# A change to a kernel

A Trainium2 kernel in Tile. Each change is traced through the code before it is run; then its result is given, and at the end why.

## The inputs

From the reference program:

~~~python
D_MODEL = 1024
BATCH = 1
SEQ = 512
DEPTH = 1
HEAD_DIM = 64
RMS_EPS = 1e-6
NEG_INF = -1e30
ATTN_SCALE = HEAD_DIM ** -0.5
POOL_WIDTH = 512
POOL_GROUPS = 4
POOL_GROUP_DIM = POOL_WIDTH // POOL_GROUPS
POOL_WINDOWS = (2, 4, 8, 16)
SWA_Q_HEADS = 8
SWA_KV_HEADS = 2
SWA_GROUP = SWA_Q_HEADS // SWA_KV_HEADS
SWA_WINDOW = 128
SWA_BLOCK = 128
SWA_WIDTH = SWA_Q_HEADS * HEAD_DIM
SWA_KV_WIDTH = SWA_KV_HEADS * HEAD_DIM
MOBA_HEADS = 8
MOBA_BLOCK = 256
MOBA_TOPK = 3
MOBA_Q_CHUNK = 64
MOBA_WIDTH = MOBA_HEADS * HEAD_DIM
N_BRANCH = 3
IN_SIZES = (POOL_WIDTH, POOL_WIDTH,
            SWA_WIDTH, SWA_KV_WIDTH, SWA_KV_WIDTH, SWA_WIDTH,
            MOBA_WIDTH, MOBA_WIDTH, MOBA_WIDTH, MOBA_WIDTH,
            N_BRANCH * D_MODEL)
IN_WIDTH = sum(IN_SIZES)
kernel_name = "hybrid_pool_swa_moba_gated_merge"
_drawn_inputs = setup_inputs
def setup_inputs(seed: int = 0) -> dict:
    key = jax.random.key(seed)
    ks = jax.random.split(key, 11)
    nrm = jax.random.normal
    x = nrm(ks[0], (BATCH, SEQ, D_MODEL), jnp.float32)
    norm_g = 1.0 + 0.05 * nrm(ks[1], (DEPTH, D_MODEL), jnp.float32)
    w_in = nrm(ks[2], (DEPTH, D_MODEL, IN_WIDTH), jnp.float32) * D_MODEL ** -0.5
    pool_w = nrm(ks[3], (DEPTH, POOL_GROUPS, POOL_GROUP_DIM, POOL_GROUP_DIM), jnp.float32) * POOL_GROUP_DIM ** -0.5
    pool_scale = 1.0 + 0.1 * nrm(ks[4], (DEPTH, POOL_WIDTH), jnp.float32)
    sink_logits = 0.5 * nrm(ks[5], (DEPTH, SWA_Q_HEADS), jnp.float32)
    w_proj_a = nrm(ks[6], (DEPTH, POOL_WIDTH, D_MODEL), jnp.float32) * POOL_WIDTH ** -0.5
    w_proj_b = nrm(ks[7], (DEPTH, SWA_WIDTH, D_MODEL), jnp.float32) * SWA_WIDTH ** -0.5
    w_proj_c = nrm(ks[8], (DEPTH, MOBA_WIDTH, D_MODEL), jnp.float32) * MOBA_WIDTH ** -0.5
    w_out = nrm(ks[9], (DEPTH, D_MODEL, D_MODEL), jnp.float32) * D_MODEL ** -0.5
    final_norm_g = 1.0 + 0.05 * nrm(ks[10], (D_MODEL,), jnp.float32)
    return {"x": x, "norm_g": norm_g, "w_in": w_in, "pool_w": pool_w, "pool_scale": pool_scale,
            "sink_logits": sink_logits, "w_proj_a": w_proj_a, "w_proj_b": w_proj_b,
            "w_proj_c": w_proj_c, "w_out": w_out, "final_norm_g": final_norm_g}
def setup_inputs(seed=0):
    import zlib
    import numpy as np
    out = dict(_drawn_inputs(seed))
    spreads = {}
    factors = {'sink_logits': 26.121}
    for name, (base, spread) in spreads.items():
        noise = np.random.default_rng([zlib.crc32(name.encode()), seed]).standard_normal(out[name].shape)
        drawn = base * np.exp(spread * noise) if base else spread * noise
        out[name] = __import__('jax').numpy.asarray(drawn.astype(out[name].dtype))
    for name, factor in factors.items():
        out[name] = (out[name] * factor).astype(out[name].dtype)
    return out
~~~

## The kernel

This version passes the check below.

~~~python
from contextlib import ExitStack
import concourse.bass as bass
import concourse.tile as tile
from concourse import mybir
from concourse._compat import with_exitstack
from concourse.masks import make_identity
F32 = mybir.dt.float32
F32R = mybir.dt.float32r
I32 = mybir.dt.int32
AF = mybir.ActivationFunctionType
OP = mybir.AluOpType
P = 128
D = 1024
S = 512
KT = D // P
NT = S // P
HD = 64
NEG = -1e30
BIG = 3e38
EPS = 1e-6
SCALE = HD ** -0.5
WINDOWS = (2, 4, 8, 16)
WIDTHS = (("ax", 512), ("az", 512), ("bq", 512), ("bk", 128), ("bv", 128), ("bz", 512),
          ("cq", 512), ("ck", 512), ("cv", 512), ("cz", 512), ("ga", D), ("gb", D), ("gc", D))
UNITS = ([("cq", i) for i in range(4)] + [("ck", 0), ("ck", 1)] + [("cv", i) for i in range(4)]
         + [("ck", 2), ("ck", 3), ("bk", 0), ("bv", 0)] + [(n, i) for n in ("bq", "ax") for i in range(4)])
PAIRS = [(n, p) for n in ("az", "bz", "cz") for p in range(2)]
LEAD = 2
EARLY = 10
START, STEP = 57, 13
ON_SCALAR = (range(4,12))
SCORE, NORM = (0, 1, 6, 6), 10
TURN_C, TURN_B = (15, 17, 21), (18, 21)
WEIGH = (27, 29)
VTURN, MIX = 12, 22
TAIL = 3
ORDER = (0, 4, 1, 5, 2, 6, 3, 7)
AFTER = 283
SUMS = (118,128,138,148)
def weight_blocks():
    names = list(UNITS) + [(n, 2 * p + f) for n, p in PAIRS for f in range(2)]
    for kind in ("ga", "gb", "gc", "pab", "pc", "wo"):
        names += [(kind, j) for j in range(KT)]
    return [(name, 512 if name[0] == "pc" else 1024) for name in names]
def weight_items():
    def seven(n, p, between=()):
        a, s13, s24, d = (((n, x, p), c) for x, c in (("A", 1024), ("S13", 1024), ("S24", 1024), ("D", 512)))
        return [a, s13, *between, s24, d]
    items = [(u, 1024) for u in UNITS]
    for n, p in PAIRS:
        items += seven(n, p)
    order = [(n, p) for n in "abc" for p in range(4)]
    proj = [(("p" + n, p), 1024) for n, p in order]
    for m, (n, p) in enumerate(order):
        items += seven("g" + n, p, proj[m - LEAD:m - LEAD + 1] if m >= LEAD else ())
    return items + proj[len(proj) - LEAD:] + [(("wo", j), 1024) for j in range(KT)]
@with_exitstack
def trunk(ctx: ExitStack, tc: tile.TileContext, a, out: bass.AP):
    nc = tc.nc
    pool = ctx.enter_context(tc.tile_pool(name="sb", bufs=1))
    psum = ctx.enter_context(tc.tile_pool(name="ps", bufs=2, space=bass.MemoryType.PSUM))
    dram = ctx.enter_context(tc.tile_pool(name="dr", bufs=1, space=bass.MemoryType.DRAM))
    def const(name, shape, dt=F32):
        return pool.tile(shape, dt, name=name, tag=name, bufs=1)
    def t2(dt, name):
        return pool.tile([P, S], dt, name=name, tag="t2", bufs=4)
    def unit(dt, name, shape=(2, S)):
        return pool.tile([P, *shape], dt, name=name, tag="u", bufs=30)
    def halves(dt, name):
        u = unit(dt, name)
        return u[:, 0, :], u[:, 1, :]
    def bank(tag, name):
        return psum.tile([P, 512], F32, name=name, tag=tag, bufs=2)
    row = {name: n for n, (name, _) in enumerate(weight_blocks())}
    items = weight_items()
    index = {name: n for n, (name, _) in enumerate(items)}
    raw_w, w_hi, w_lo = {}, {}, {}
    done = {"load": 0, "split": 0}
    def raw_tile(n):
        raw_w[n] = pool.tile([P, 1024], F32, name=f"wr{n}", tag="wr", bufs=7)
        return raw_w[n]
    def load(m):
        (kind, *part, i), cols = items[m]
        t = raw_tile(m)
        if kind in ("pa", "pb", "pc"):
            r = row["pc" if kind == "pc" else "pab", 2 * i]
            c = slice(512, 1024) if kind == "pb" else slice(0, 512)
            nc.sync.dma_start(t.rearrange("p (b c) -> p b c", b=2),
                              a["w"][r:r + 2, :, c].rearrange("b p c -> p b c"))
            return
        if not part:
            nc.sync.dma_start(t[:, :cols], a["w"][row[kind, i]][:, :cols])
            return
        f1 = row[kind, 2 * i]
        if part == ["A"]:
            nc.sync.dma_start(t, a["w"][f1])
        elif part == ["S24"]:
            nc.sync.dma_start(t, a["w"][f1])
            nc.gpsimd.dma_start(t[:, 512:], a["w"][f1][:, :512], accum_op=OP.add)
            s1 = raw_w[index[kind, "S13", i]][:, 512:]
            for half in range(2):
                nc.gpsimd.dma_start(t[:, half * 512:(half + 1) * 512], s1, accum_op=OP.add)
        elif part == ["D"]:
            nc.sync.dma_start(t[:, :512], a["w"][f1 + 1][:, 512:])
        else:
            nc.sync.dma_start(t.rearrange("p (b c) -> p b c", b=2),
                              a["w"][f1:f1 + 2, :, :512].rearrange("b p c -> p b c"))
            nc.gpsimd.dma_start(t, a["w"][f1 + 1], accum_op=OP.add)
    def load_upto(n):
        while done["load"] <= min(n, len(items) - 1):
            load(done["load"])
            done["load"] += 1
    def parts_of(n):
        w_hi[n] = pool.tile([P, 1024], F32R, name=f"wh{n}", tag="wh", bufs=4)
        w_lo[n] = pool.tile([P, 1024], F32R, name=f"wl{n}", tag="wl", bufs=4)
    def split_cols(n, c):
        nc.scalar.copy(w_hi[n][:, c], raw_w[n][:, c])
        (nc.gpsimd if 4 <= n < 8 else nc.vector).tensor_sub(w_lo[n][:, c], raw_w[n][:, c], w_hi[n][:, c].bitcast(F32))
    def split_upto(n):
        while done["split"] <= min(n, len(items) - 1):
            m = done["split"]
            load_upto(m)
            parts_of(m)
            split_cols(m, slice(0, items[m][1]))
            done["split"] += 1
            load_upto(m + (6 if m > 16 else 4))
    def weights(name, ahead=3):
        n = index[name]
        split_upto(n + ahead)
        return w_hi[n], w_lo[n]
    def split(src, name):
        hi, lo = halves(F32R, name)
        nc.scalar.copy(hi, src)
        nc.vector.tensor_sub(lo, src, hi.bitcast(F32))
        return hi, lo
    def mm3(ps, lh, ll, rh, rl, start, stop, more=False):
        nc.tensor.matmul(ps, lh, rh, start=start, stop=False, skip_group_check=more)
        nc.tensor.matmul(ps, lh, rl, start=False, stop=False, skip_group_check=more)
        nc.tensor.matmul(ps, ll, rh, start=False, stop=stop, skip_group_check=more)
    opening = ctx.enter_context(ExitStack())
    opening.enter_context(tc.manual_schedule())
    one = const("one", [P, 1])
    nc.vector.memset(one, 1.0)
    nc.scalar.sqrt(one, one)
    zero = const("zero", [P, P])
    nc.vector.memset(zero, 0.0)
    warm = bank("T", "ps_warm")
    for n in range(2):
        nc.tensor.matmul(warm, zero, zero[:, 0:1].to_broadcast([P, 512]), start=True, stop=True)
    g_sb = const("g_sb", [P, KT])
    nc.scalar.dma_start(g_sb, a["norm_g"])
    xT = [h for k in range(0, KT, 2) for h in halves(F32, f"xT{k}")]
    for n in range(2):
        raw_tile(n)
    for k in range(KT):
        nc.sync.dma_start(xT[k], a["xT"][:, k, :])
        if k % 2 == 0:
            c = slice(k * P, (k + 2) * P)
            for n in range(2):
                nc.sync.dma_start(raw_w[n][:, c], a["w"][n][:, c])
    done["load"] = 2
    load_upto(3)
    xn = [unit(F32, f"xn{t}", (D,)) for t in range(NT)]
    for t in range(NT):
        nc.sync.dma_start(xn[t], a["x"][t * P:(t + 1) * P, :])
    sink_sb = const("sink_sb", [P, 8])
    nc.gpsimd.dma_start(sink_sb, bass.AP(tensor=a["sink"].tensor, offset=a["sink"].offset, ap=[[0, P], [1, 8]]))
    psc_sb = const("psc_sb", [P, 4])
    nc.gpsimd.dma_start(psc_sb, a["pool_scale"])
    ident = const("ident", [P, P])
    make_identity(nc, ident)
    mask_c = const("mask_c", [P, 512])
    nc.gpsimd.memset(mask_c, 0.0)
    nc.gpsimd.affine_select(out=mask_c[:, 384:], in_=mask_c[:, 384:], compare_op=OP.is_ge, fill=NEG,
                            base=0, pattern=[[-1, P]], channel_multiplier=1)
    mask_s = const("mask_s", [P, 256])
    nc.gpsimd.memset(mask_s, 0.0)
    nc.gpsimd.affine_select(out=mask_s[:, :P], in_=mask_s[:, :P], compare_op=OP.is_gt, fill=NEG,
                            base=0, pattern=[[1, P]], channel_multiplier=-1)
    nc.gpsimd.affine_select(out=mask_s[:, P:], in_=mask_s[:, P:], compare_op=OP.is_ge, fill=NEG,
                            base=0, pattern=[[-1, P]], channel_multiplier=1)
    count = const("count", [P, 16], I32)
    nc.gpsimd.iota(count, pattern=[[1, 16]], base=1, channel_multiplier=0)
    inv_count = const("inv_count", [P, 16])
    nsink = const("nsink", [P, 8])
    xg = []
    for n in range(2):
        parts_of(n)
    first = [bank("big", f"acc{n}") for n in range(2)]
    for k in range(KT):
        hi, lo = halves(F32R, f"xg{k}")
        nc.scalar.activation(hi, xT[k], AF.Copy, scale=g_sb[:, k:k + 1])
        nc.vector.scalar_tensor_tensor(lo, xT[k], g_sb[:, k:k + 1], hi.bitcast(F32),
                                       op0=OP.mult, op1=OP.subtract)
        xg.append((hi, lo))
        if k % 2 == 0:
            for n in range(2):
                split_cols(n, slice(k * P, (k + 2) * P))
        for n in range(2):
            c = slice(k * P, (k + 1) * P)
            mm3(first[n], w_hi[n][:, c], w_lo[n][:, c], hi, lo, k == 0, k == KT - 1)
    nc.vector.tensor_copy(inv_count, count)
    nc.vector.reciprocal(inv_count, inv_count)
    nc.vector.tensor_scalar_mul(nsink, sink_sb, -1.0)
    done["split"] = 2
    small = const("small", [P, 32])
    rstd = const("rstd", [P, NT])
    nscale = const("nscale", [P, NT])
    rstd_bc = const("rstd_bc", [P, S])
    hT, hpair = {}, {}
    def square(t):
        junk = pool.tile([P, 1280], F32, name=f"junk{t}", tag="p", bufs=2)
        nc.scalar.activation(junk[:, :D], xn[t], AF.Square, accum_out=small[:, t:t + 1])
    def norm_rows():
        nc.vector.tensor_scalar(small[:, 4:8], small[:, 0:4], 0.25 / D, 0.25 * EPS, op0=OP.mult, op1=OP.add)
        v, y, z = small[:, 4:8], small[:, 8:12], small[:, 12:16]
        nc.scalar.sqrt(y, v)
        nc.vector.reciprocal(z, y)
        nc.vector.tensor_mul(z, z, v)
        nc.vector.tensor_add(z, z, y)
        nc.vector.reciprocal(rstd, z)
        nc.vector.tensor_scalar_mul(nscale, rstd, -SCALE)
    def norm_bcast():
        ps = bank("T", "ps_bc")
        for t in range(NT):
            nc.tensor.transpose(ps[:, t * P:(t + 1) * P], rstd[:, t:t + 1].to_broadcast([P, P]), ident)
        nc.scalar.copy(rstd_bc, ps)
    def normed(k):
        tmp = t2(F32, f"ht{k}")
        nc.vector.scalar_tensor_tensor(tmp, xT[k], g_sb[:, k:k + 1], rstd_bc, op0=OP.mult, op1=OP.mult)
        i, x = k % 4, k // 4
        if x == 0:
            hpair[i] = unit(F32R, f"hh{i}"), unit(F32R, f"hl{i}")
        hi, lo = (u[:, x, :] for u in hpair[i])
        nc.scalar.copy(hi, tmp)
        hT[k] = hi, lo, tmp
    def normed_rest(k):
        hi, lo, tmp = hT[k]
        nc.vector.tensor_sub(lo, tmp, hi.bitcast(F32))
        hT[k] = hi, lo
    parts, full, both, away = {}, {}, {}, {}
    pw = []
    vt = {}
    def aside(kind, p):
        if (kind, p) not in away:
            away[kind, p] = dram.tile([P, 2, S], F32, name=f"dr{kind}{p}", tag=f"dr{kind}{p}")
        return away[kind, p]
    def back(kind):
        for p in range(2):
            both[kind, p] = unit(F32, f"{kind}{p}")
            nc.sync.dma_start(both[kind, p], away[kind, p])
    def evacuate(u, ps):
        kind, i = u
        if kind == "ck" and UNITS.index(u) < EARLY:
            scaled = t2(F32, f"{kind}{i}s")
            nc.vector.tensor_mul(scaled, ps, rstd_bc)
            ps = scaled
        if kind in ("cq", "ck", "bq", "bk"):
            hi, lo = split(ps, f"{kind}{i}")
            top, low = slice(0, HD), slice(HD, P)
            if kind[1] == "q":
                two = parts[u] = unit(F32R, f"{kind}{i}two")
                moves = ((two, top, 0, hi, top), (two, low, 0, lo, top),
                         (two, low, 1, hi, low), (two, top, 1, lo, low))
            else:
                his, los = parts[u] = unit(F32R, f"{kind}{i}his"), unit(F32R, f"{kind}{i}los")
                moves = [(two, to, side, src, of) for two, src in ((his, hi), (los, lo))
                         for to, side, of in ((top, 0, top), (low, 0, top), (low, 1, low), (top, 1, low))]
            for two, to, side, src, of in moves:
                nc.sync.dma_start(two[to, side, :].bitcast(F32), src[of, :].bitcast(F32))
        else:
            full[u] = t2(F32, f"{kind}{i}")
            nc.scalar.copy(full[u], ps)
            if kind == "ax":
                pool_windows(i)
    def keep_v(t, ps):
        p3 = ps.rearrange("p (h d) -> p h d", h=8)
        vt[t] = unit(F32R, f"v{t}", (8, 2, HD))
        hi, lo = vt[t][:, :, 0, :], vt[t][:, :, 1, :]
        nc.scalar.activation(hi, p3, AF.Copy, scale=rstd[:, t:t + 1])
        nc.vector.scalar_tensor_tensor(lo, p3, rstd[:, t:t + 1], hi.bitcast(F32), op0=OP.mult, op1=OP.subtract)
    def turn_v(u):
        src = full.pop(u)
        ps = bank("T", "ps_v8")
        for t in range(NT):
            nc.tensor.transpose(ps[:, t * P:(t + 1) * P], src[:, t * P:(t + 1) * P], ident)
        p4 = ps.rearrange("p (t h d) -> p t h d", t=NT, h=2)
        vt["b"] = unit(F32R, "vb", (NT, 2, 2, HD))
        for n in range(2):
            hi, lo = vt["b"][:, :, n, 0, :], vt["b"][:, :, n, 1, :]
            nc.scalar.copy(hi, p4[:, :, n, :])
            nc.vector.tensor_sub(lo, p4[:, :, n, :], hi.bitcast(F32))
    def pool_windows(i):
        w = WINDOWS[i]
        x = full.pop(("ax", i))
        cur, n = x, 1
        while n < w:
            nxt = t2(F32, f"xs{i}_{n}")
            nc.gpsimd.tensor_copy(nxt[:, :n], cur[:, :n])
            nc.vector.tensor_add(nxt[:, n:], cur[:, n:], cur[:, :S - n])
            cur, n = nxt, 2 * n
        pooled = t2(F32, f"pooled{i}")
        nc.vector.scalar_tensor_tensor(pooled, cur, 1.0 / w, x, op0=OP.mult, op1=OP.subtract)
        e = w - 1
        nc.vector.tensor_mul(pooled[:, :e], cur[:, :e], inv_count[:, :e])
        nc.vector.tensor_sub(pooled[:, :e], pooled[:, :e], x[:, :e])
        parts["pooled", i] = split(pooled, f"po{i}")
    def pool_weights():
        pw_raw = t2(F32, "pw_raw")
        nc.gpsimd.dma_start(pw_raw, a["pool_w"])
        pw.extend(split(pw_raw, "pw"))
    def pool_mix(i):
        ps = bank("PV", f"ps_mix{i}")
        c = slice(i * P, (i + 1) * P)
        mm3(ps, pw[0][:, c], pw[1][:, c], *parts["pooled", i], True, True)
        o = t2(F32, f"oa{i}")
        nc.scalar.activation(o, ps, AF.Copy, scale=psc_sb[:, i:i + 1])
        nc.sync.dma_start(aside("oa", i // 2)[:, i % 2, :], o)
    heads, exps = {}, []
    class Head:
        pass
    def head(s):
        if s not in heads:
            h = heads[s] = Head()
            h.moba = s < 8
            n = s if h.moba else s - 8
            h.block, h.par = divmod(n, 2)
            h.rows = slice(h.par * HD, (h.par + 1) * HD)
            h.sink = h.block + 4 * h.par
            h.v = (lambda j: vt[j][:, n, :, :]) if h.moba else (lambda j: vt["b"][:, j, h.par, :, :])
            h.q = parts["cq" if h.moba else "bq", h.block]
            h.k = parts[("ck", h.block) if h.moba else ("bk", 0)]
            h.p = pool.tile([P, 1280], F32, name=f"p{s}", tag="p", bufs=2)
            h.st = pool.tile([P, 16], F32, name=f"st{s}", tag="st", bufs=4)
            h.pt, h.o = {}, None
        return heads[s]
    def place(h, i):
        if h.moba:
            return 64 * i * (i + 1), (i + 1) * P, 0
        return 256 * i, P if i == 0 else 256, max(0, i - 1) * P
    def score(s, i):
        h = head(s)
        at, n, k0 = place(h, i)
        wide = max(n, 192)
        ps = bank("S", f"ps_s{s}_{i}")
        qc, kc = slice(i * P, (i + 1) * P), slice(k0, k0 + wide)
        nc.tensor.matmul(ps[:, :wide], h.q[:, h.par, qc], h.k[0][:, h.par, kc], start=True, stop=False)
        nc.tensor.matmul(ps[:, :wide], h.q[:, h.par, qc], h.k[1][:, h.par, kc], start=False, stop=True)
        dst = h.p[:, at:at + n]
        if h.moba:
            mask, scale, least = mask_c[:, 512 - n:], nscale[:, i:i + 1], BIG
        else:
            mask, scale, least = mask_s[:, 256 - n:], -SCALE, nsink[:, h.sink:h.sink + 1]
        nc.vector.tensor_tensor_reduce(out=dst, in0=ps[:, :n], in1=mask, scale=scale, scalar=least,
                                       op0=OP.add, op1=OP.min, accum_out=h.st[:, i:i + 1])
        exps.append(nc.scalar.activation(dst, dst, AF.Exp, bias=h.st[:, i:i + 1], scale=-1.0,
                                         accum_out=h.st[:, 4 + i:5 + i]))
        if i == NT - 1 and not h.moba:
            exps[-1] = nc.scalar.activation(h.st[:, 8:12], h.st[:, 0:4], AF.Exp, bias=sink_sb[:, h.sink:h.sink + 1])
    def normalise(s):
        h = head(s)
        if not h.moba:
            nc.vector.tensor_add(h.st[:, 4:8], h.st[:, 4:8], h.st[:, 8:12])
        nc.vector.reciprocal(h.st[:, 12:16], h.st[:, 4:8])
        for i in range(NT):
            at, n, _ = place(h, i)
            dst = h.p[:, at:at + n]
            if s in ON_SCALAR:
                nc.scalar.activation(dst, dst, AF.Copy, scale=h.st[:, 12 + i:13 + i])
            else:
                nc.vector.tensor_scalar_mul(dst, dst, h.st[:, 12 + i:13 + i])
    def turn(s, b):
        h = head(s)
        if h.moba:
            cells = ([(0, i) for i in range(4)], [(1, i) for i in range(1, 4)],
                     [(2, 2), (2, 3), None, (3, 3)])[b]
        else:
            cells = ([(0, 0), (0, 1), (2, 2), (2, 3)], [(1, 1), (1, 2), None, (3, 3)])[b]
        ps = bank("T", f"ps_t{s}_{b}")
        x, gap = 0, None
        for cell in cells:
            if cell is None:
                gap = x
                x += 64
                continue
            j, i = cell
            at, n, k0 = place(h, i)
            off = at + j * P - k0
            nc.tensor.transpose(ps[:, x:x + P], h.p[:, off:off + P], ident)
            x += P
        hi, lo = halves(F32R, f"pt{s}_{b}")
        if gap is None:
            spans = [slice(0, x)]
        else:
            spans = [slice(0, gap), slice(gap + 64, x)]
            for t in (hi, lo):
                nc.gpsimd.memset(t[:, gap:gap + 64].bitcast(F32), 0.0)
        for c in spans:
            nc.scalar.copy(hi[:, c], ps[:, c])
            nc.vector.tensor_sub(lo[:, c], ps[:, c], hi[:, c].bitcast(F32))
        h.pt[b] = hi, lo
    def weigh(s, half):
        h = head(s)
        if h.moba:
            steps = [(0, 0, 0, 512, 0), (1, 1, 0, 384, 128), (2, 2, 0, 256, 256), (2, 3, 256, 192, 320)]
        else:
            steps = [(0, 0, 0, 256, 0), (0, 2, 256, 256, 256), (1, 1, 0, 256, 128), (1, 3, 256, 192, 320)]
        if h.o is None:
            h.o = bank("PV", f"ps_o{s}")
        for n in (0, 1) if half == 0 else (2, 3):
            b, j, x, w, q0 = steps[n]
            v = h.v(j)
            for e in range(2):
                nc.tensor.matmul(h.o[:, q0:q0 + w], v, h.pt[b][e][:, x:x + w],
                                 start=n == 0 and e == 0, stop=n == 3 and e == 1)
        if half == 1:
            kind = "oc" if h.moba else "ob"
            both_parts = t2(F32, f"op{s}")
            nc.scalar.copy(both_parts, h.o)
            o = aside(kind, h.block // 2)[h.rows, h.block % 2, :]
            nc.sync.dma_start(o, both_parts[:HD, :])
            nc.gpsimd.dma_start(o, both_parts[HD:, :], accum_op=OP.add)
    sums = {}
    def sums_ready(i):
        r = unit(F32, f"r{i}")
        s4 = unit(F32, f"s4{i}", (4, 256))
        nc.vector.tensor_add(r, *(u.bitcast(F32) for u in hpair[i]))
        b11, b21 = r[:, 0, :256], r[:, 1, :256]
        nc.vector.tensor_sub(s4[:, 0:2, :], r[:, 0, :].rearrange("p (a c) -> p a c", a=2), r[:, :, 256:])
        nc.vector.tensor_sub(s4[:, 2, :], s4[:, 1, :], b11)
        nc.vector.tensor_add(s4[:, 3, :], s4[:, 2, :], b21)
        hi, lo = unit(F32R, f"Th{i}", (4, 256)), unit(F32R, f"Tl{i}", (4, 256))
        nc.scalar.copy(hi, s4)
        nc.vector.tensor_sub(lo, s4, hi.bitcast(F32))
        sums[i] = hi, lo
    def rows_part(k0, c):
        return [(hT[k][0][:, c], hT[k][1][:, c]) for k in range(k0, k0 + 4)]
    def seven(n, p, dst, tags, between=None, function=None):
        sn = unit(F32, f"sn{n}{p}", (4, 256))
        left, right = slice(0, 256), slice(256, 512)
        pa, pb, pd = (bank(tag, f"ps_{x}{n}{p}") for tag, x in zip(tags, "abd"))
        def product(ps, part, half, h, start):
            wh, wl = weights((n, part, p))
            for i in range(4):
                c = slice(half * 512 + i * P, half * 512 + (i + 1) * P)
                mm3(ps[:, left], wh[:, c], wl[:, c], *h[i], start and i == 0, i == 3, not start)
                if i % 2 == 1:
                    tick()
            return ps[:, left]
        def total(q):
            return [(sums[i][0][:, q, :], sums[i][1][:, q, :]) for i in range(4)]
        nc.scalar.copy(sn[:, 0, :], product(pa, "A", 0, rows_part(0, left), True))
        nc.scalar.copy(sn[:, 3, :], product(pd, "S13", 0, total(1), True))
        c11 = product(pb, "A", 1, rows_part(4, left), True)
        nc.vector.tensor_add(dst[:, 0, left], c11, sn[:, 0, :])
        if between:
            between(0)
        nc.scalar.copy(sn[:, 1, :], product(pa, "S24", 0, total(2), False))
        if function:
            function(dst[:, 0, left], dst[:, 0, left])
        c21 = product(pd, "D", 0, total(3), False)
        nc.vector.tensor_sub(dst[:, 1, left], c21, sn[:, 1, :])
        nc.scalar.copy(sn[:, 2, :], product(pa, "S13", 1, total(0), False))
        nc.vector.tensor_sub(dst[:, 1, right], sn[:, 3, :], sn[:, 2, :])
        if between:
            between(1)
        c12 = product(pa, "S24", 1, rows_part(4, right), False)
        if function:
            function(dst[:, 1, :], dst[:, 1, :])
            function(dst[:, 0, right], c12, (n, p) == ("gc", 3))
        else:
            nc.scalar.copy(dst[:, 0, right], c12)
    todo = {}
    def at(chunk, f, *args):
        todo.setdefault(chunk, []).append((f, args))
    chunk_of = {u: KT * n for n, u in enumerate(UNITS)}
    for n, c in ((2, 15), (3, 16), (4, 22), (5, 28), (6, 34), (7, 40), (8, 49), (9, 57), (10, 65), (11, 73)):
        at(c, split_upto, n)
    for n, c in ((0, 17), (1, 18)):
        at(c, evacuate, UNITS[n], first[n])
    for t, c in enumerate((19, 21, 23, 25)):
        at(c, square, t)
    at(27, norm_rows)
    at(32, norm_bcast)
    for n, k in enumerate(ORDER):
        at(32 + 3 + 5 * n, normed, k)
        at(32 + 5 + 5 * n, normed_rest, k)
    at(chunk_of["ax", 0], pool_weights)
    for u in UNITS:
        if u[0] == "bv":
            at(chunk_of[u] + VTURN, turn_v, u)
        if u[0] == "ax":
            at(chunk_of[u] + MIX, pool_mix, u[1])
    for s in range(16):
        c = START + STEP * s
        for i, d in enumerate(SCORE):
            at(c + d, score, s, i)
        at(c + NORM, normalise, s)
        for b, d in enumerate(TURN_C if s < 8 else TURN_B):
            at(c + d, turn, s, b)
        for half, d in enumerate(WEIGH):
            at(c + d, weigh, s, half)
    for i2, c in enumerate(SUMS):
        at(c, sums_ready, i2)
    chunk = 15
    def tick():
        nonlocal chunk
        for f, args in todo.pop(chunk, ()):
            f(*args)
        chunk += 1
    tick()
    for n, u in enumerate(UNITS[2:], 2):
        if n == 6:
            opening.close()
        src = xg if n < EARLY else hT
        wh, wl = weights(u, 0 if n < EARLY else 2)
        if u[0] == "cv":
            if u[1] == 0:
                vb = [bank(("big", "PV")[t // 2], f"acc_v{t}") for t in range(NT)]
            for m in range(8):
                k, t = 2 * u[1] + m // 4, m % 4
                tc_, c = slice(t * P, (t + 1) * P), slice(m // 4 * 512, (m // 4 + 1) * 512)
                mm3(vb[t], src[k][0][:, tc_], src[k][1][:, tc_], wh[:, c], wl[:, c], k == 0, k == KT - 1)
                if k == KT - 1:
                    keep_v(t, vb[t])
                tick()
            continue
        ps = bank("big" if n >= 6 else "PV" if n < 4 else "S", f"acc_{u[0]}{u[1]}")
        for m in range(KT):
            k = m if n < EARLY else ORDER[m]
            c = slice(k * P, (k + 1) * P)
            mm3(ps, wh[:, c], wl[:, c], src[k][0], src[k][1], m == 0, m == KT - 1)
            if m == KT - 1:
                evacuate(u, ps)
            tick()
    for n, p in PAIRS:
        z = unit(F32, f"{n}{p}")
        seven(n, p, z, ("big", "PV", "big"))
        nc.sync.dma_start(aside(n, p), z)
    y, merged, ms = {}, {}, {}
    def gated(n):
        with tc.issue_after(exps[-1].ins):
            for p in range(2):
                z = both[n + "z", p]
                nc.scalar.activation(z, z, AF.Silu)
        for i in range(4):
            o, z = (both[kind, i // 2][:, i % 2, :] for kind in ("o" + n, n + "z"))
            nc.vector.tensor_mul(o, o, z)
            y[n, i] = split(o, f"y{n}{i}")
    def sigmoid(out_, in_, last=False):
        ins = nc.scalar.activation(out_, in_, AF.Sigmoid)
        if last:
            with tc.issue_after(ins.ins):
                nc.scalar.sqrt(one, one)
    def project(n, p, sig, f):
        wh, wl = weights(("p" + n, p))
        if n == "a" and f == 0:
            ms[p] = unit(F32, f"m{p}")
        j, m = 2 * p + f, ms[p][:, f, :]
        ps = bank("T", f"ps_p{n}{j}")
        for i in range(4):
            c = slice(f * 512 + i * P, f * 512 + (i + 1) * P)
            mm3(ps, wh[:, c], wl[:, c], *y[n, i], i == 0, i == 3)
            tick()
        if n == "a":
            nc.vector.tensor_mul(m, ps, sig[:, f, :])
        else:
            t = t2(F32, f"t{n}{j}")
            nc.vector.tensor_mul(t, ps, sig[:, f, :])
            nc.vector.tensor_add(m, m, t)
        if n == "c":
            merged[j] = split(m, f"mg{j}")
    def sigmoids():
        with tc.issue_after(exps[-1].ins):
            for sig in early:
                sigmoid(sig, sig)
    early = []
    at(AFTER - 10, back, "az")
    at(AFTER - 10, back, "oa")
    at(AFTER, gated, "a")
    at(AFTER, sigmoids)
    waiting = []
    def between(f):
        if len(waiting) > LEAD:
            project(*waiting[0], f)
            if f == 1:
                n, p, _ = waiting.pop(0)
                if p == 0 and n != "c":
                    back("ob" if n == "a" else "oc")
                    back("bz" if n == "a" else "cz")
                if p == 1 and n != "c":
                    gated("b" if n == "a" else "c")
    for m, (n, p) in enumerate((n, p) for n in "abc" for p in range(4)):
        sig = unit(F32, f"sig{n}{p}")
        if m < LEAD - 1:
            early.append(sig)
        waiting.append((n, p, sig))
        seven("g" + n, p, sig, ("big", "PV", "big" if m < LEAD else "S"), between, None if m < LEAD - 1 else sigmoid)
    while waiting:
        n, p, sig = waiting.pop(0)
        for f in range(2):
            project(n, p, sig, f)
    assert not todo, sorted(todo)
    acc = [unit(F32, f"acc{t}", (D,)) for t in range(NT)]
    for t in range(NT):
        nc.gpsimd.dma_start(acc[t], a["x"][t * P:(t + 1) * P, :])
    fg_sb = halves(F32, "fg")
    for n in range(2):
        nc.gpsimd.dma_start(fg_sb[n], bass.AP(tensor=a["fg"].tensor, offset=a["fg"].offset + n * 512,
                                              ap=[[0, P], [1, 512]]))
    last = list(range(KT - TAIL, KT))
    accs, wo = {}, {}
    prod = {}
    def tail_mm(t, hf, js, lo=0, hi=512):
        tc_, c = slice(t * P, (t + 1) * P), slice(hf * 512 + lo, hf * 512 + hi)
        new = (t, hf, lo) not in accs
        if new:
            accs[t, hf, lo] = bank({0: "S", 1: "PV", 2: "T", 3: "big"}[t] if lo == 0 else "S", f"ps_z{t}{hf}{lo}")
        for n, j in enumerate(js):
            mm3(accs[t, hf, lo][:, :hi - lo], merged[j][0][:, tc_], merged[j][1][:, tc_],
                wo[j][0][:, c], wo[j][1][:, c], new and n == 0, j == (last[0] - 1 if (t, hf) == (3, 1) and j < last[0] else KT - 1))
    for j in range(KT - TAIL):
        wo[j] = weights(("wo", j))
        for t in range(NT):
            for hf in range(2):
                tail_mm(t, hf, [j])
    c31 = slice(512, 1024)
    nc.vector.tensor_add(acc[3][:, c31], acc[3][:, c31], accs.pop((3, 1, 0)))
    for j in last:
        wo[j] = weights(("wo", j))
    ss = const("ss", [P, 48])
    def col(t, n):
        return ss[:, 12 * t + n:12 * t + n + 1]
    def tail_sum(t, hf, part, lo=0, hi=512):
        c = slice(hf * 512 + lo, hf * 512 + hi)
        add = nc.vector.tensor_add(acc[t][:, c], acc[t][:, c], accs[t, hf, lo][:, :hi - lo])
        junk = pool.tile([P, 1280], F32, name=f"sq{t}{part}", tag="p", bufs=2)
        nc.scalar.activation(junk[:, lo:hi], acc[t][:, c], AF.Square, accum_out=col(t, part))
        v = nc.vector.tensor_scalar(col(t, 3 + part), col(t, part), 0.25 / D, 0.25 * EPS if part == 0 else
                                    col(t, 2 + part), op0=OP.mult, op1=OP.add)
        return add, v
    def tail_mul(t, hf, eng, lo=0, hi=512):
        if not prod.get((t, 0)):
            prod[t, 0], prod[t, 1] = halves(F32, f"yo{t}")
        eng.tensor_mul(prod[t, hf][:, lo:hi], acc[t][:, hf * 512 + lo:hf * 512 + hi], fg_sb[hf][:, lo:hi])
    def tail_factor(t, part):
        v, y, z, r = col(t, 3 + part), col(t, 6), col(t, 7), col(t, 8)
        nc.scalar.sqrt(y, v)
        nc.vector.reciprocal(z, y)
        nc.vector.scalar_tensor_tensor(z, z, v, y, op0=OP.mult, op1=OP.add)
        nc.vector.reciprocal(r, z)
    def tail_store(t):
        rows = slice(t * P, (t + 1) * P)
        nc.vector.tensor_scalar_mul(prod[t, 1], prod[t, 1], col(t, 8))
        nc.scalar.activation(prod[t, 0], prod[t, 0], AF.Copy, scale=col(t, 8))
        for hf in (1, 0):
            nc.sync.dma_start(out[rows, hf * 512:(hf + 1) * 512], prod[t, hf])
    for t, hf in ((0, 0), (0, 1), (1, 0), (1, 1)):
        tail_mm(t, hf, last[:-1])
    for t, hf in ((0, 0), (0, 1), (1, 0), (1, 1)):
        tail_mm(t, hf, last[-1:])
        tail_sum(t, hf, hf)
        tail_mul(t, hf, nc.vector if t == 1 else nc.gpsimd)
    tail_mm(2, 0, last)
    tail_sum(2, 0, 0)
    tail_mul(2, 0, nc.gpsimd)
    tail_factor(0, 1)
    tail_factor(1, 1)
    tail_store(0)
    tail_mm(2, 1, last)
    tail_sum(2, 1, 1)
    tail_mul(2, 1, nc.gpsimd)
    tail_store(1)
    tail_factor(2, 1)
    tail_mm(3, 0, last)
    tail_sum(3, 0, 0)
    tail_mm(3, 1, last, 0, 256)
    tail_sum(3, 1, 1, 0, 256)
    tail_mm(3, 1, last, 256, 512)
    add, v = tail_sum(3, 1, 2, 256, 512)
    tail_store(2)
    tail_mul(3, 0, nc.gpsimd)
    with tc.issue_after(add.ins):
        tail_mul(3, 1, nc.vector, 0, 256)
    with tc.issue_after(v.ins):
        tail_mul(3, 1, nc.vector, 256, 512)
    tail_factor(3, 2)
    tail_store(3)
def _layout(x, norm_g, w_in, pool_w, pool_scale, sink_logits, w_proj_a, w_proj_b, w_proj_c, w_out,
            final_norm_g):
    import numpy as np
    f = lambda v: np.asarray(v)
    x, w_in, w_out = f(x)[0], f(w_in)[0], f(w_out)[0]
    cols, o = {}, 0
    for n, width in WIDTHS:
        cols[n] = w_in[:, o:o + width]
        o += width
    def pairs(v, axis):
        s = list(v.shape)
        s[axis:axis + 1] = [2, 4, HD]
        return np.swapaxes(v.reshape(s), axis, axis + 1).reshape(v.shape)
    cols["bq"], cols["bz"] = pairs(cols["bq"], 1), pairs(cols["bz"], 1)
    proj = {"a": f(w_proj_a)[0], "b": pairs(f(w_proj_b)[0], 0), "c": f(w_proj_c)[0]}
    def block(w, j):
        k = w.shape[0] // P
        return w[:, j * P:(j + 1) * P].reshape(k, P, P).transpose(1, 0, 2).reshape(P, k * P)
    blocks = weight_blocks()
    w = np.zeros((len(blocks), P, 1024), x.dtype)
    for n, ((kind, j), width) in enumerate(blocks):
        if kind == "pab":
            w[n, :, :512], w[n, :, 512:] = block(proj["a"], j), block(proj["b"], j)
        elif kind == "pc":
            w[n, :, :512] = block(proj["c"], j)
        elif kind == "wo":
            w[n] = w_out[j * P:(j + 1) * P, :]
        elif kind == "cv":
            w[n] = cols[kind][2 * j * P:2 * (j + 1) * P].reshape(2, P, 512).transpose(1, 0, 2).reshape(P, 1024)
        else:
            w[n] = block(cols[kind], j)
    return {
        "x": x,
        "xT": x.T.reshape(KT, P, S).transpose(1, 0, 2),
        "norm_g": f(norm_g)[0].reshape(KT, P).T,
        "w": w,
        "pool_w": f(pool_w)[0].transpose(1, 0, 2).reshape(P, 512),
        "pool_scale": f(pool_scale)[0].reshape(4, P).T,
        "sink": f(sink_logits)[0],
        "fg": f(final_norm_g),
    }
def kernel(**inputs):
    import numpy as _np
    import concourse.bacc as _bacc
    import concourse.tile as _tile
    from concourse import mybir as _mybir
    from concourse.bass_utils import run_bass_kernel_spmd as _run
    nc = _bacc.Bacc("TRN2", target_bir_lowering=False, num_devices=1)
    arrays, args = {}, {}
    for name, v in _layout(**inputs).items():
        v = _np.ascontiguousarray(v)
        arrays[f"in_{name}"] = v
        args[name] = nc.dram_tensor(f"in_{name}", v.shape, _mybir.dt.from_np(v.dtype), kind="ExternalInput").ap()
    out = nc.dram_tensor("out_0", (S, D), _mybir.dt.float32, kind="ExternalOutput").ap()
    with _tile.TileContext(nc) as tc:
        trunk(tc, args, out)
    r = _run(nc, [arrays], core_ids=[0])
    return r.results[0]["out_0"].reshape(1, S, D)
~~~

## The check

Each version is built for the chip and then run in the instruction-level simulator with its race detector on. The run must end, and the outputs must be finite and agree with the reference within bounds. A version can fail by a data race, a semaphore race, a deadlock, NaN or inf, wrong values, a read of memory that it has not written, or a refusal by the build. The simulator fills memory that was never written with NaN and refuses most reads of bytes that still belong to an earlier tile. Tile gives a tile its slot at its first write; tiles of one tag take their slots in the order in which the code first writes them, while other ready work may be reordered; a deadlock over slots is found when the kernel is built. The race detector takes semaphore waits and drains, with what follows from them, as order. Queue order serves between TensorE's matmuls and transposes, except in the row-tile case below; on another engine it does not order a compute instruction's write after an earlier compute instruction's read, whatever the distance. It also counts as data races, when nothing orders them, two engines on one PSUM bank and 32-partition quadrant, reads included; two matmuls from different row tiles of one tiling mode into one bank and quadrant; and two Pool instructions in which different Q7 cores both read or both write the same 16 partitions, the cores being counted from each operand's start partition. A wait on an engine's compute instruction covers its earlier compute instructions. Most reads of SBUF or PSUM bytes last written under another tensor's name are refused, padding included.

## Change 1, to the kernel above

~~~diff
--- before.py
+++ after.py
@@ -25,9 +25,9 @@
 UNITS = ([("cq", i) for i in range(4)] + [("ck", 0), ("ck", 1)] + [("cv", i) for i in range(4)]
          + [("ck", 2), ("ck", 3), ("bk", 0), ("bv", 0)] + [(n, i) for n in ("bq", "ax") for i in range(4)])
 PAIRS = [(n, p) for n in ("az", "bz", "cz") for p in range(2)]
-LEAD = 2
+LEAD = 1
 EARLY = 10
-START, STEP = 57, 13
+START, STEP = 57, 12
 ON_SCALAR = (range(4,12))
 SCORE, NORM = (0, 1, 6, 6), 10
 TURN_C, TURN_B = (15, 17, 21), (18, 21)
@@ -35,7 +35,7 @@
 VTURN, MIX = 12, 22
 TAIL = 3
 ORDER = (0, 4, 1, 5, 2, 6, 3, 7)
-AFTER = 283
+AFTER = 268
 SUMS = (118,128,138,148)
 def weight_blocks():
     names = list(UNITS) + [(n, 2 * p + f) for n, p in PAIRS for f in range(2)]
@@ -59,13 +59,12 @@
     nc = tc.nc
     pool = ctx.enter_context(tc.tile_pool(name="sb", bufs=1))
     psum = ctx.enter_context(tc.tile_pool(name="ps", bufs=2, space=bass.MemoryType.PSUM))
-    dram = ctx.enter_context(tc.tile_pool(name="dr", bufs=1, space=bass.MemoryType.DRAM))
     def const(name, shape, dt=F32):
         return pool.tile(shape, dt, name=name, tag=name, bufs=1)
     def t2(dt, name):
         return pool.tile([P, S], dt, name=name, tag="t2", bufs=4)
     def unit(dt, name, shape=(2, S)):
-        return pool.tile([P, *shape], dt, name=name, tag="u", bufs=30)
+        return pool.tile([P, *shape], dt, name=name, tag="u", bufs=32)
     def halves(dt, name):
         u = unit(dt, name)
         return u[:, 0, :], u[:, 1, :]
@@ -77,10 +76,12 @@
     raw_w, w_hi, w_lo = {}, {}, {}
     done = {"load": 0, "split": 0}
     def raw_tile(n):
-        raw_w[n] = pool.tile([P, 1024], F32, name=f"wr{n}", tag="wr", bufs=7)
+        raw_w[n] = pool.tile([P, 1024], F32, name=f"wr{n}", tag="wr", bufs=5)
         return raw_w[n]
     def load(m):
         (kind, *part, i), cols = items[m]
+        if part == ["S24"]:
+            return
         t = raw_tile(m)
         if kind in ("pa", "pb", "pc"):
             r = row["pc" if kind == "pc" else "pab", 2 * i]
@@ -94,12 +95,6 @@
         f1 = row[kind, 2 * i]
         if part == ["A"]:
             nc.sync.dma_start(t, a["w"][f1])
-        elif part == ["S24"]:
-            nc.sync.dma_start(t, a["w"][f1])
-            nc.gpsimd.dma_start(t[:, 512:], a["w"][f1][:, :512], accum_op=OP.add)
-            s1 = raw_w[index[kind, "S13", i]][:, 512:]
-            for half in range(2):
-                nc.gpsimd.dma_start(t[:, half * 512:(half + 1) * 512], s1, accum_op=OP.add)
         elif part == ["D"]:
             nc.sync.dma_start(t[:, :512], a["w"][f1 + 1][:, 512:])
         else:
@@ -120,10 +115,17 @@
         while done["split"] <= min(n, len(items) - 1):
             m = done["split"]
             load_upto(m)
+            if "S24" in items[m][0]:
+                kind, _, p = items[m][0]
+                a_, s13 = (index[kind, x, p] for x in ("A", "S13"))
+                raw_w[m], s13 = raw_w[a_], raw_w[s13]
+                one_, two_ = slice(0, 512), slice(512, 1024)
+                nc.vector.tensor_add(raw_w[m][:, one_], raw_w[m][:, one_], s13[:, two_])
+                nc.vector.tensor_add(raw_w[m][:, two_], raw_w[m][:, two_], raw_w[m][:, one_])
             parts_of(m)
             split_cols(m, slice(0, items[m][1]))
             done["split"] += 1
-            load_upto(m + (6 if m > 16 else 4))
+            load_upto(m + 4)
     def weights(name, ahead=3):
         n = index[name]
         split_upto(n + ahead)
@@ -238,17 +240,14 @@
         hi, lo, tmp = hT[k]
         nc.vector.tensor_sub(lo, tmp, hi.bitcast(F32))
         hT[k] = hi, lo
-    parts, full, both, away = {}, {}, {}, {}
+    parts, full, both = {}, {}, {}
     pw = []
     vt = {}
-    def aside(kind, p):
-        if (kind, p) not in away:
-            away[kind, p] = dram.tile([P, 2, S], F32, name=f"dr{kind}{p}", tag=f"dr{kind}{p}")
-        return away[kind, p]
-    def back(kind):
-        for p in range(2):
-            both[kind, p] = unit(F32, f"{kind}{p}")
-            nc.sync.dma_start(both[kind, p], away[kind, p])
+    def kept(kind, i):
+        if i % 2 == 0:
+            both[kind, i // 2] = unit(F32, f"{kind}{i}")
+            full[kind, i], full[kind, i + 1] = both[kind, i // 2][:, 0, :], both[kind, i // 2][:, 1, :]
+        return full[kind, i]
     def evacuate(u, ps):
         kind, i = u
         if kind == "ck" and UNITS.index(u) < EARLY:
@@ -273,6 +272,11 @@
             nc.scalar.copy(full[u], ps)
             if kind == "ax":
                 pool_windows(i)
+    def silus():
+        with tc.issue_after(exps[-1].ins):
+            for n, p in PAIRS:
+                z = both[n, p]
+                nc.scalar.activation(z, z, AF.Silu)
     def keep_v(t, ps):
         p3 = ps.rearrange("p (h d) -> p h d", h=8)
         vt[t] = unit(F32R, f"v{t}", (8, 2, HD))
@@ -313,9 +317,7 @@
         ps = bank("PV", f"ps_mix{i}")
         c = slice(i * P, (i + 1) * P)
         mm3(ps, pw[0][:, c], pw[1][:, c], *parts["pooled", i], True, True)
-        o = t2(F32, f"oa{i}")
-        nc.scalar.activation(o, ps, AF.Copy, scale=psc_sb[:, i:i + 1])
-        nc.sync.dma_start(aside("oa", i // 2)[:, i % 2, :], o)
+        nc.scalar.activation(kept("oa", i), ps, AF.Copy, scale=psc_sb[:, i:i + 1])
     heads, exps = {}, []
     class Head:
         pass
@@ -415,9 +417,11 @@
                                  start=n == 0 and e == 0, stop=n == 3 and e == 1)
         if half == 1:
             kind = "oc" if h.moba else "ob"
+            if h.par == 0:
+                kept(kind, h.block)
             both_parts = t2(F32, f"op{s}")
             nc.scalar.copy(both_parts, h.o)
-            o = aside(kind, h.block // 2)[h.rows, h.block % 2, :]
+            o = full[kind, h.block][h.rows, :]
             nc.sync.dma_start(o, both_parts[:HD, :])
             nc.gpsimd.dma_start(o, both_parts[HD:, :], accum_op=OP.add)
     sums = {}
@@ -449,21 +453,29 @@
             return ps[:, left]
         def total(q):
             return [(sums[i][0][:, q, :], sums[i][1][:, q, :]) for i in range(4)]
-        nc.scalar.copy(sn[:, 0, :], product(pa, "A", 0, rows_part(0, left), True))
-        nc.scalar.copy(sn[:, 3, :], product(pd, "S13", 0, total(1), True))
-        c11 = product(pb, "A", 1, rows_part(4, left), True)
-        nc.vector.tensor_add(dst[:, 0, left], c11, sn[:, 0, :])
+        def first():
+            nc.scalar.copy(sn[:, 0, :], product(pa, "A", 0, rows_part(0, left), True))
+        def seventh():
+            nc.scalar.copy(sn[:, 3, :], product(pd, "S13", 0, total(1), True))
+        def second():
+            c11 = product(pb, "A", 1, rows_part(4, left), True)
+            nc.vector.tensor_add(dst[:, 0, left], c11, sn[:, 0, :])
+            if function:
+                function(dst[:, 0, left], dst[:, 0, left])
+        def sixth():
+            nc.scalar.copy(sn[:, 1, :], product(pa, "S24", 0, total(2), False))
+        def fourth():
+            c21 = product(pd, "D", 0, total(3), False)
+            nc.vector.tensor_sub(dst[:, 1, left], c21, sn[:, 1, :])
+        def fifth():
+            nc.scalar.copy(sn[:, 2, :], product(pa, "S13", 1, total(0), False))
+            nc.vector.tensor_sub(dst[:, 1, right], sn[:, 3, :], sn[:, 2, :])
         if between:
-            between(0)
-        nc.scalar.copy(sn[:, 1, :], product(pa, "S24", 0, total(2), False))
-        if function:
-            function(dst[:, 0, left], dst[:, 0, left])
-        c21 = product(pd, "D", 0, total(3), False)
-        nc.vector.tensor_sub(dst[:, 1, left], c21, sn[:, 1, :])
-        nc.scalar.copy(sn[:, 2, :], product(pa, "S13", 1, total(0), False))
-        nc.vector.tensor_sub(dst[:, 1, right], sn[:, 3, :], sn[:, 2, :])
-        if between:
-            between(1)
+            order = first, seventh, second, lambda: between(0), sixth, fourth, fifth, lambda: between(1)
+        else:
+            order = first, seventh, sixth, second, fifth, fourth
+        for step in order:
+            step()
         c12 = product(pa, "S24", 1, rows_part(4, right), False)
         if function:
             function(dst[:, 1, :], dst[:, 1, :])
@@ -534,17 +546,12 @@
                 evacuate(u, ps)
             tick()
     for n, p in PAIRS:
-        z = unit(F32, f"{n}{p}")
-        seven(n, p, z, ("big", "PV", "big"))
-        nc.sync.dma_start(aside(n, p), z)
+        kept(n, 2 * p)
+        seven(n, p, both[n, p], ("big", "PV", "big"))
     y, merged, ms = {}, {}, {}
     def gated(n):
-        with tc.issue_after(exps[-1].ins):
-            for p in range(2):
-                z = both[n + "z", p]
-                nc.scalar.activation(z, z, AF.Silu)
         for i in range(4):
-            o, z = (both[kind, i // 2][:, i % 2, :] for kind in ("o" + n, n + "z"))
+            o, z = full["o" + n, i], full[n + "z", i]
             nc.vector.tensor_mul(o, o, z)
             y[n, i] = split(o, f"y{n}{i}")
     def sigmoid(out_, in_, last=False):
@@ -575,8 +582,7 @@
             for sig in early:
                 sigmoid(sig, sig)
     early = []
-    at(AFTER - 10, back, "az")
-    at(AFTER - 10, back, "oa")
+    at(AFTER, silus)
     at(AFTER, gated, "a")
     at(AFTER, sigmoids)
     waiting = []
@@ -585,9 +591,6 @@
             project(*waiting[0], f)
             if f == 1:
                 n, p, _ = waiting.pop(0)
-                if p == 0 and n != "c":
-                    back("ob" if n == "a" else "oc")
-                    back("bz" if n == "a" else "cz")
                 if p == 1 and n != "c":
                     gated("b" if n == "a" else "c")
     for m, (n, p) in enumerate((n, p) for n in "abc" for p in range(4)):
@@ -595,7 +598,7 @@
         if m < LEAD - 1:
             early.append(sig)
         waiting.append((n, p, sig))
-        seven("g" + n, p, sig, ("big", "PV", "big" if m < LEAD else "S"), between, None if m < LEAD - 1 else sigmoid)
+        seven("g" + n, p, sig, ("big", "PV", "big" if m < LEAD else "S"), between if len(waiting) > LEAD else None, None if m < LEAD - 1 else sigmoid)
     while waiting:
         n, p, sig = waiting.pop(0)
         for f in range(2):
~~~

### Trace

1. Hunks in order.
- Constants: `LEAD` 2→1, `STEP` 13→12, `AFTER` 283→268.
- DRAM pool gone; tag `u` 30→32 slots, tag `wr` 7→5.
- `load` skips S24. `split_upto` now builds S24 in the A raw tile with two `tensor_add`; lookahead is always `m + 4`.
- `aside`/`back` become `kept`; `silus` is added; `pool_mix` and `weigh` write SBUF units.
- `seven` is cut into local step functions with two orders.
- The PAIRS loop, `gated`, the `at` calls and the gate loop follow.

2. Space. A `u` slot is 2×512×4 = 4 KiB and a `wr` slot 1024×4 = 4 KiB. +2 and −2 cancel, so the SBUF total is unchanged. PSUM tags are untouched.

3. S24 values. The old left half is A[:512]+S13[512:]; the old right half is A[512:]+A[:512]+S13[512:]. The new adds give one_ = A1+S13b, then two_ = A2+one_, the same sums. A's own split is traced earlier (item m−2 or m−3), so Tile puts the overwrite after those reads. S13's raw tile is read only. The second add reads what the first wrote on VectorE; the Trainium skill's Vector engine page says such a read needs a semaphore, and Tile tracks this RAW. Values close.

4. Raw ring of 5. Units: splitting m loads m+4, so m..m+4 fill five slots and m+4 takes the slot of m−1, already split. In the opening, tiles 0..3 are loaded, then split 2 loads 4, 5, 6; 5 and 6 take the slots of 0 and 1, both split earlier. With a projection: A(n), S13(n+1), proj(n+2), D(n+4), A'(n+5), S13'(n+6) are six tiles, the last loaded after proj's split and before S24's. Does S13' wait for ever? Proj's tile is free after its split, and S24's inputs arrived earlier, so either way a slot opens without S13'. Closed.

5. `seven` arithmetic. pa takes first, sixth, fifth, c12 in both orders, as before. pd takes seventh, then fourth. pb takes second. sn0 is written before second reads it, sn1 before fourth, sn3 before fifth. Only first, second and seventh start a group, each in its own bank. The local name `first` hides the outer list only inside `seven`, which does not use it. The sigmoid on dst[:,0,left] now follows its own add. Closed.

6. The `wh`/`wl` ring of 4. With no projection, item n+4 takes A's slot after second and n+5 takes S13's after fifth; neither is needed by this `seven`. With a projection, D(n+4) takes A's slot, freed by second, which precedes fourth on PE. S24 has its own slot. No cycle.

7. Chunk counts. Twenty units from chunk 16 reach 176; six pairs of 14 reach 260; ga0 covers 260..273. The last head starts at 57+180 = 237 and its weigh is at 266. 268 falls inside ga0, so `silus`, `gated("a")` and the empty `sigmoids` run after az/bz/cz and oa exist. At m=1 `waiting` holds 2 > 1, so a0 is projected with y ready. `weight_items` puts proj[m−1] in gate m, matching that use. Nothing stays in `todo`. Gate m=1 moves to tag S after the scores. Closed.

8. `kept`. ax0 mix creates oa0 for i=0, i=1 reuses it; i=2 makes another. Heads 0, 4, 8, 12 make oc0, oc2, ob0, ob2. Each row half gets a plain DMA, then an accumulate ordered by Tile on the overlap. The skill's DMA page warns that accumulates beside other accesses lose writes; Tile's wait orders these. Both row halves are written before `gated`. The z units are wholly written by `seven`. Closed.

9. Slots of `u`, first tight spot. Does Tl3 (chunk 148) fit? Held: hpair 8, sums 6, vt 4, oc 2, bk 2, vb 1, bq 4, pw 1 = 28. pt6_0 and pt6_1 go with weigh half 0, which needs no new unit. s4, Th3, Tl3 make 31 of 32.

10. Next, pt7_1 at 158. Held: 16 + vt 4 + oc 2 + bk 2 + vb 1 + bq 4 + pw 1 + po0 1 + pt7_0 1 = 32. po0 waits for the matmuls of `pool_mix(0)`, which are traced later (166). Is this a deadlock? All transposes of head 7 can finish: ps_t7_0 is evacuated to pt7_0, leaving two T banks for ps_t7_1 and ps_t7_2. Then p7 frees, head 9 takes p9, its scores run, and bq0 is released. pt7_1 gets that slot; weigh half 0 then frees two pt units, vt0 and vt1. It closes, by reordering.

11. The pairs. At cz0 (232): 16 + oc 2 + oa 2 + ob 2 + bk 2 + vb 1 + bq3 1 + az 2 + bz 2 = 30, plus sn and cz0 = 32. Heads 14 and 15 release bq3 and bk by scores that need no unit. At 268: 16+12+sn+sig = 30, y0 and y1 make 32, then oa0 and az0 go. Closed.

12. Gates. In ga2, m1 asks for a 33rd unit, but sn frees after fifth, which needs none. Then `gated("b")` adds y units; bz goes by in-place multiplies first. In ga3: 16 + oc 2 + cz 2 + ya 4 + yb 4 + m 2 + sig_a2 + sn = 32, and sig_a3 would be the 33rd. sn cannot go without sig_a3, nor sig_a2 without m2. What can go? `nc.vector.tensor_mul(o, o, z)` of `gated("c")` is in place, needs no unit, and its inputs are complete since about chunk 268. As ready work it can run ahead and releases both cz units, leaving 31 with sig_a3. m2 then makes 32 and sig_a2 frees.

13. gb0 after that: 16 + oc 2 + 8 y + m 3 + sig_a3 = 30, sn and sig_b0 make 32; sn frees for m3, and a3's end frees ya. From there the count falls below 31 through yc, mg and the tail. Closed.

14. Weighing. Values, names, PSUM use and hazards close. The only real exposure is slot deadlock in tag `u`: steps 10 and 12 fit only because ready work (such as head 9's scores, `gated("c")`'s multiplies) may overtake. The riskiest new access is the first write of sig_a3, closed by `nc.vector.tensor_mul(o, o, z)` freeing cz early. The forecast is a pass, with deadlock as the alternative.

Verdict before the run: it passes the check (chance of passing: 72 in 100).

### Result

The version passed the check. It also gave the right result on a Trainium2 chip.

## Why change 1 passed

A near version deadlocked:

~~~text
DeadlockException: Deadlock detected!
Tile sigb0_3663 (needed by I-3719, InstTensorTensor from kernel.py::455) is waiting for a slot of tag 'u' of pool 'sb' (bufs=29); all of that tag's slots are held by Th0_1119, Th1_1254, Th2_1359, Th3_1460, Tl0_1120, Tl1_1255, Tl2_1360, Tl3_1461, hh0_388, hh1_450, hh2_516, hh3_590, hl0_389, hl1_451, hl2_517, hl3_591, m0_3376, m1_3546, siga2_3313, siga3_3483, sngb0_3664, ya0_3268, ya1_3272, ya2_3276, ya3_3280, yb0_3634, yb1_3638, yb2_3642, yb3_3646.
Tile ps_pa6_3889 (needed by I-3890, InstMatmult from kernel.py::137) is waiting for a slot of tag 'T' of pool 'ps' (bufs=2); all of that tag's slots are held by ps_pa4_3727, ps_pa5_3797.
[cut]
~~~

From that version to this one (the hunks that bear on the fault; 13 others are left out):

~~~diff
--- before.py
+++ after.py
@@ -26,7 +26,7 @@
          + [("ck", 2), ("ck", 3), ("bk", 0), ("bv", 0)] + [(n, i) for n in ("bq", "ax") for i in range(4)])
 PAIRS = [(n, p) for n in ("az", "bz", "cz") for p in range(2)]
-LEAD = 2
+LEAD = 1
 EARLY = 10
-START, STEP = 57, 13
+START, STEP = 57, 12
 ON_SCALAR = (range(4,12))
 SCORE, NORM = (0, 1, 6, 6), 10
@@ -66,5 +65,5 @@
         return pool.tile([P, S], dt, name=name, tag="t2", bufs=4)
     def unit(dt, name, shape=(2, S)):
-        return pool.tile([P, *shape], dt, name=name, tag="u", bufs=29)
+        return pool.tile([P, *shape], dt, name=name, tag="u", bufs=32)
     def halves(dt, name):
         u = unit(dt, name)
@@ -535,15 +547,10 @@
             tick()
     for n, p in PAIRS:
-        z = unit(F32, f"{n}{p}")
-        seven(n, p, z, ("big", "PV", "big"))
-        nc.sync.dma_start(aside(n, p), z)
+        kept(n, 2 * p)
+        seven(n, p, both[n, p], ("big", "PV", "big"))
     y, merged, ms = {}, {}, {}
     def gated(n):
-        with tc.issue_after(exps[-1].ins):
-            for p in range(2):
-                z = both[n + "z", p]
-                nc.scalar.activation(z, z, AF.Silu)
         for i in range(4):
-            o, z = (both[kind, i // 2][:, i % 2, :] for kind in ("o" + n, n + "z"))
+            o, z = full["o" + n, i], full[n + "z", i]
             nc.vector.tensor_mul(o, o, z)
             y[n, i] = split(o, f"y{n}{i}")
~~~

Tag `u` is the tight place. The near version has 29 slots and `LEAD = 2`, and all 29 are held: `Th`/`Tl` 8, `hh`/`hl` 8, `ya` 4, `yb` 4, m0, m1, siga2, siga3, sngb0. sigb0, the 30th, is first written by `nc.vector.tensor_add(dst[:, 0, left], c11, sn[:, 0, :])`. The unit m2 follows sigb0 in first-write order, so project a2 cannot finish. siga2 and the T banks ps_pa4 and ps_pa5 then stay held (a reading of the code; the message names only waiting tiles and holders). The kernel before the change has the same order but `bufs=30`, so sigb0 fits and sn later makes room for m2.

With `LEAD = 1`, siga2 is gone before gb0. oc now stays in SBUF, however. At gb0 the units are 16, oc 2, y 8, m0 to m2, siga3, sngb0 and sigb0, exactly 32 under `bufs=32`. m3 then takes the slot that sngb0 leaves after `fifth`, which needs no unit.

The two cz units are absent from that count only because the multiplies of `gated("c")` run early: `nc.vector.tensor_mul(o, o, z)` is in place and takes no slot. The rule, first write in code order with other ready work reordered, is stated by the check.

The trace in hindsight. Steps 12 and 13 decided it: 32 units at gb0 with cz released early by an in-place multiply, the same tile at which the near version stalled.

Step 9 is false at "first tight spot": at chunk 143 the evacuation of bq3 asks for two units on top of hpair 8, sums 6, vt 4, cq3 1, ck3 2, oc 2, bk 2, vb 1, bq 3 and pt5 3, which makes 34 in code order. It closes because the two weigh halves of head 5 release pt5 and take no unit.

Step 11 is false at "plus sn and cz0 = 32": pt13_0 and pt13_1, first written at chunks 213 + 18 = 231 and 213 + 21 = 234, ahead of cz0 in code order, are left out, so the sum is 34. It still closes, because pt13_0 goes with weigh half 0 and pt13_1 with weigh half 1, which take no unit, and bq3 and bk go with scores that take no unit.

Step 13 is false at "the count falls below 31": at gb3 the units are 16, yb 4, yc 4, m 4, sigb2, sn and sigb3, which is 31, and gc0 repeats it.

The pass settles that enough reordering for steps 10 and 12 was available to the build.

To carry over. When a change alters a tag's slot count or how long tiles stay resident, list that tag's holders at each tight first write in code order, and check that whatever must free a slot there needs no later slot of the same tag.
